# A change to a kernel

A Trainium2 kernel in raw Bass. Each change is traced through the code before it is run; then its result is given, and at the end why.

## The inputs

From the reference program:

~~~python
D_MODEL = 1024
BATCH = 1
SEQ = 256
DEPTH = 1
BRANCH_WIDTH = 512
N_BRANCH = 4
GDN_HEADS = 4
GDN_DK = 128
GDN_DV = 128
GDN_CONV = 4
GDN_CHUNK = 64
GDN_QK = GDN_HEADS * GDN_DK
GDN_V = GDN_HEADS * GDN_DV
CONF_WIDTH = BRANCH_WIDTH
CONF_KERNEL = 31
GMLP_WIDTH = BRANCH_WIDTH
GMLP_GROUPS = 4
GMLP_CHUNK = 128
SC_WIDTH = BRANCH_WIDTH
SC_KERNEL = 3
MOE_GROUPS = 8
MOE_PER_GROUP = 8
N_EXPERTS = MOE_GROUPS * MOE_PER_GROUP
MOE_TOPK = 2
D_EXPERT = 512
MOE_BLOCK = 256
EPS = 1e-6
SPLIT_SIZES = (GDN_QK, GDN_QK, GDN_V, GDN_V, GDN_HEADS, GDN_HEADS,
               2 * CONF_WIDTH, 2 * GMLP_WIDTH, 3 * SC_WIDTH, N_BRANCH * D_MODEL)
SPLIT_POINTS = tuple(int(p) for p in np.cumsum(SPLIT_SIZES)[:-1])
D_IN = int(sum(SPLIT_SIZES))
kernel_name = 'hybrid_gated_parallel_mixers_hier_moe'
~~~

The reference program's inputs, by name, type and shape:

~~~text
x: float32 [1, 256, 1024]
mix_norm_w: float32 [1, 1024]
w_in: float32 [1, 1024, 9736]
gdn_conv_w: float32 [1, 4, 1536]
gdn_A_log: float32 [1, 4]
gdn_dt_bias: float32 [1, 4]
gdn_norm_w: float32 [1, 128]
conf_conv_w: float32 [1, 31, 512]
conf_conv_b: float32 [1, 512]
conf_ln_w: float32 [1, 512]
conf_ln_b: float32 [1, 512]
gmlp_ln_w: float32 [1, 512]
gmlp_ln_b: float32 [1, 512]
gmlp_w_s: float32 [1, 4, 128, 128]
gmlp_b_s: float32 [1, 4, 128]
sc_conv_w: float32 [1, 3, 512]
w_branch: float32 [1, 4, 512, 1024]
w_out: float32 [1, 1024, 1024]
moe_norm_w: float32 [1, 1024]
router_grp: float32 [1, 1024, 8]
router_exp: float32 [1, 1024, 64]
w_gate: float32 [1, 64, 1024, 512]
w_up: float32 [1, 64, 1024, 512]
w_down: float32 [1, 64, 512, 1024]
final_norm_w: float32 [1024]
~~~

## The kernel

This version passes the check below. Parts that the changes do not touch are left out, as marked.

~~~python
import concourse.bass as bass
from concourse import mybir
from contextlib import ExitStack
def hybrid_trunk_kernel(nc, x, mix_norm_w, w_in, gdn_conv_w, gdn_A_log, gdn_dt_bias, gdn_norm_w,
                        conf_conv_w, conf_conv_b, conf_ln_w, conf_ln_b, gmlp_ln_w, gmlp_ln_b,
                        gmlp_w_s, gmlp_b_s, sc_conv_w, w_branch, w_out, moe_norm_w, router_grp,
                        router_exp, w_gate, w_up, w_down, final_norm_w, out):
    f32 = mybir.dt.float32
    f32r = mybir.dt.float32r
    u32 = mybir.dt.uint32
    ALU = mybir.AluOpType
    ACT = mybir.ActivationFunctionType
    AXX = mybir.AxisListType.X
    P = 128
    _, SEQ, D = x.shape
    NT = SEQ // P
    KC = D // P
    BW = w_branch.shape[2]
    NCH = BW // P
# ... lines 20 to 22 left out
    CTAPS = conf_conv_w.shape[1]
    STAPS = sc_conv_w.shape[1]
    NG = router_grp.shape[2]
    NE = router_exp.shape[2]
    EG = NE // NG
# ... lines 28 to 30 left out
    EB = 4
    SL = P // EB
    NB = NE // EB
    HK = KC // 2
# ... lines 35 to 53 left out
    NF = len(FRONT)
# ... lines 55 to 58 left out
    NJ = 2 * NF
# ... lines 60 to 64 left out
    def front_full(m):
        return f"ring_full{front_slot(m)}", 16 * sum(1 for i in range(m + 1) if front_slot(i) == front_slot(m))
# ... lines 67 to 87 left out
    with ctx:
        def sb(name, shape, dt=f32):
            return ctx.enter_context(nc.sbuf_tensor(name, shape, dt))
# ... lines 91 to 106 left out
            def at(self, name, n):
                for events in ONCE.values():
                    if name in events:
                        return self[name], events.index(name) + 1
                return self[name], n
        S = Signals()
# ... lines 113 to 119 left out
        conf_pad = sb("conf_pad", [P, NCH, CTAPS - 1 + SEQ])
# ... lines 121 to 125 left out
        def hi_part(j):
            m = j // 2
            k = chunks(m) // 2 if m in TOKEN_MAJOR else chunks(m)
            return hi_buffer(j).rearrange("p (k n) -> p k n", k=k)
# ... lines 130 to 136 left out
        def weights(j):
            return lo_part(j, ring)
# ... lines 139 to 193 left out
        lo_strict = sb("lo_strict", [P, P])
        same_chunk = sb("same_chunk", [P, P])
        NM = 6
        merge = sb("merge", [P, NM, P])
        merge_lo = sb("merge_lo", [P, P])
        prm = sb("prm", [P, NCH, 52])
        w_mix = sb("w_mix", [P, KC])
        w_abs = sb("w_abs", [P, KC, 2 * H])
        w_abs_hi = sb("w_abs_hi", [P, KC, 2 * H], f32r)
        w_abs_lo = sb("w_abs_lo", [P, KC, 2 * H], f32r)
        wcT = sb("wcT", [P, H, P])
        small = sb("small", [P, 256])
# ... lines 206 to 210 left out
        RLW, RLB = RCB + 1, RCB + 2
# ... lines 212 to 243 left out
        bank = [ctx.enter_context(nc.psum_tensor(f"bank{i}", [P, 512], f32)) for i in range(8)]
        def bank4(b):
            return bank[b][:, :].rearrange("p (h d) -> p h d", h=4)
        X0, X1, Y0, Y1 = 4, 5, 6, 7
        x2 = arena[:, 2:4, 0:D]
        xm = arena[:, 4:6, 0:D]
        xmT = arena[:, 7:9, 0:D].rearrange("p a (k t) -> p a k t", k=HK)
# ... lines 251 to 257 left out
        w_rt = blk(12)[:, 0:KC * (NG + NE)].rearrange("p (k e) -> p k e", k=KC)
        tabs = blk(10)[:, 0:4 * NT * NE].rearrange("p (n t e) -> p n t e", n=4, t=NT)
        assigned, weight, slot, tmp64 = tabs[:, 0], tabs[:, 1], tabs[:, 2], tabs[:, 3]
# ... lines 261 to 263 left out
        lg = blk(15)[:, 512:512 + NT * (NG + NE)].rearrange("p (t e) -> p t e", t=NT)
        zeros = conf_pad[:, 0, 0:P]
        upper_strict = sb("upper_strict", [P, P])
        iota_s = sb("iota_s", [P, SL])
        npass_f = sb("npass_f", [P, 8])
# ... lines 269 to 277 stand in the diff
            for t in range(NT):
                sp.dma_start(x_sb[:, t, :], x[0, t * P:(t + 1) * P, :]).then_inc(S[f"x_loaded{t}"], 16)
            for m, (kind, c) in enumerate(FRONT):
                slot_m = ring[:, front_slot(m), :]
                if m >= 4:
# ... lines 283 to 302 left out
            def batch(it, b, first=False):
                for j in range(PB):
                    dst = ring[:, j % R, :]
                    if j < 2 * HK:
# ... lines 307 to 311 left out
                    else:
                        src = w_down[0, bass.ds(b * EB, EB)].rearrange(
                            "e (p j) n -> p e j n", j=FC)[:, :, j - 2 * HK, :]
# ... lines 315 to 324 left out
            n = sp.value_load(npass_i[0:1, 0:1], min_val=1, max_val=SEQ // SL)
# ... lines 326 to 330 left out
        def _(pool):
            made = [0]
            def put(ins):
                made[0] += 1
                ins.then_inc(S["pool_chain"], 1)
                pool.wait_ge(*S.at("pool_chain", made[0]))
# ... lines 337 to 354 left out
            put(nc.gpsimd.memset(conf_pad[:, :, 0:CTAPS - 1], 0.0))
# ... lines 356 to 369 left out
            put(nc.gpsimd.memset(upper_strict[:, :], 1.0))
            keep(upper_strict[:, :], [[1, P]], -1, -1)
            put(nc.gpsimd.iota(iota_s[:, :], pattern=[[1, SL]], base=0, channel_multiplier=0,
                               allow_small_or_imprecise_dtypes=True))
            pool.sem_inc(S["masks_ready"], 1)
            def split_lo(first, last):
                for j in range(2 * first, 2 * last + 2):
                    if j not in LO_BY_DVE:
                        pool.wait_ge(*S.at("hi_ready", j + 1))
                        nc.gpsimd.tensor_tensor(lo_part(j), weights(j), plain(hi_part(j)),
                                                ALU.subtract).then_inc(S["lo_pool"], 1)
            pool.wait_ge(*S.at("ws_taken", 1))
            nc.gpsimd.affine_select(out=wcT[:, :, :], in_=wcT[:, :, :], compare_op=ALU.is_ge, fill=0.0, base=0,
                                    pattern=[[0, H], [1, P]], channel_multiplier=-1).then_inc(S["wc_ready"], 1)
            def power(ready, done, dst, src):
                pool.wait_ge(*S.at(ready, 1))
                nc.gpsimd.tensor_tensor(dst, src, mhalf[:, 0:src.shape[-1]], ALU.pow).then_inc(S[done], 1)
            split_lo(PQ, PV)
            power("ssk_ready", "rk_ready", rk, ssk)
            split_lo(PCA, PCA)
            power("ssq_ready", "rq_ready", rq, ssq)
            split_lo(PCG, PGU)
            power("gm_var", "gm_rstd", rv, rv)
            split_lo(PG2A, PG1A)
            power("sso_ready", "ro_ready", ro, sso)
            power("cf_var", "cf_rstd", rv, rv)
            split_lo(PG1B, PO1)
# ... lines 397 to 403 left out
        def _(pe):
            mm = nc.tensor.matmul
            def unit(m, h):
# ... lines 407 to 415 left out
                nk = NCH if kind == "branch" else KC
                src_h, src_l = (src_hi, BRANCH_LO[c0]) if kind == "branch" else (xnT_hi, xnT_lo)
                j = 2 * m + q
                for c in range(2):
# ... lines 420 to 425 stand in the diff
                        mm(out_c, w_h, x_l, start=False, stop=False)
                        last = mm(out_c, w_l, x_h, start=False, stop=k == nk - 1)
                last.then_inc(S["proj_done"], 1)
            def token_piece(m):
                for half in range(2):
                    j = 2 * m + half
                    pe.wait_ge(*S.at(*lo_made(j)))
                    for t in range(NT):
# ... lines 434 to 439 left out
                        for kj in range(KC // 2):
# ... lines 441 to 447 left out
                            w_h, w_l = hi_part(j)[:, kj, :], lo_part(j)[:, kj, :]
                            mm(dst[:, :], t_h, w_h, start=k == 0, stop=False)
                            mm(dst[:, :], t_h, w_l, start=False, stop=False)
                            last = mm(dst[:, :], t_l, w_h, start=False, stop=k == KC - 1)
# ... lines 452 to 457 left out
            pe.wait_ge(*S.at("ident_ready", 1))
            pe.wait_ge(*S.at("xn_ready", NT))
            for k in range(KC):
                for t in range(NT):
# ... lines 462 to 468 stand in the diff
                    last = tr(bank[X0][:, c * 52:c * 52 + NPRM], prm_rows[:, c * P:(c + 1) * P], NPRM)
                last.then_inc(S["prm_done"], 1)
                pe.wait_ge(*S.at("ws_loaded", 16))
                for g in range(H):
                    last = tr(bank4(X1)[:, g, :], ws_sb[:, g, :])
                last.then_inc(S["ws_done"], 1)
            def beta_and_g():
                pe.wait_ge(*S.at("wab_split", 2))
                for t in range(NT):
                    ab_t = bank[Y0][:, t * 2 * H:(t + 1) * 2 * H]
                    for k in range(KC):
                        x_h, x_l = (v[:, k, t * P:(t + 1) * P] for v in (xnT_hi, xnT_lo))
                        w_h, w_l = w_abs_hi[:, k, :], w_abs_lo[:, k, :]
                        mm(ab_t, x_h, w_h, start=k == 0, stop=False)
                        mm(ab_t, x_h, w_l, start=False, stop=False)
                        last = mm(ab_t, x_l, w_h, start=False, stop=k == KC - 1)
                last.then_inc(S["ab_done"], 1)
            def decays():
                pe.wait_ge(*S.at("g_ready", 1))
                pe.wait_ge(*S.at("pads_ready", 1))
                for t in range(NT):
                    g_t = th(gl)[:, t, :]
                    mm(bank[Y1][:, t * 2 * H:t * 2 * H + H], up_incl[:, :], g_t, start=True, stop=True)
                    last = mm(bank[Y1][:, t * 2 * H + H:(t + 1) * 2 * H], same_chunk[:, :], g_t,
# ... lines 493 to 496 left out
                for t in range(NT):
                    for h in range(H):
                        last = mm(bank4(X0 + t)[:, h, :], g_wide[:, t, h, :], up_incl[:, :], start=True, stop=True)
# ... lines 500 to 509 left out
            def products(waits, done, dst0, lhsT, rhs):
                for name, n in waits:
                    pe.wait_ge(*S.at(name, n))
                for t in range(NT):
                    for h in range(H):
                        last = mm(bank4(dst0 + t)[:, h, :], lhsT[:, t, h, :], rhs[:, t, h, :], start=True, stop=True)
# ... lines 516 to 519 left out
            def merge_w(n):
                waits = [("U_taken", n), ("AT_taken" if n == 1 else "W_taken", 1 if n == 1 else n - 1)]
                if n < NM - 1:
                    products(waits, "TU_done", X0, V_, U_)
                products(waits, "TUt_done", Y0, U_, V_)
            def solve():
                products([("vb_ready", NT), ("W_taken", NM - 1)], "u_done", X0, V_, vb_tok)
                products([("kbg_ready", 1)], "wT_done", Y0, kbg_tok, V_)
            def chunk_v(c):
# ... lines 529 to 534 left out
                for h in range(H):
                    last = mm(bank4(X0 + t)[r, h, :], wT[:, t, h, r], state[:, h, :], start=True, stop=True)
# ... lines 537 to 555 left out
            def mixed():
# ... lines 557 to 559 left out
                for g in range(H):
                    for t in range(NT):
                        o = (g % 2) * SEQ + t * P
                        last = mm(bank[X0 + g // 2][:, o:o + P], gm_v[:, t, g * P:(g + 1) * P], wcT[:, g, :],
# ... lines 564 to 580 left out
            def o_back():
                pe.wait_ge(*S.at("on_ready", 1))
                for h in range(H):
                    for t in range(NT):
                        last = tr(bank[X0 + h // 2][:, (h % 2) * SEQ + t * P:(h % 2) * SEQ + (t + 1) * P],
                                  o_tok[:, t, h, :])
                last.then_inc(S["oT_done"], 1)
            after = {
# ... lines 589 to 591 left out
                (PV, 1): [lambda: transposes("q_act", ("decay_taken", "egl_ready"), "qf_done", X0, lambda t, h: q_ch[:, h, t * P:(t + 1) * P])],
                (PCA, 0): [lambda: transposes("kn_ready", ("sqk_done",), "kb_done", Y0, lambda t, h: k_tok[:, t, h, :])],
                (PCA, 1): [lambda: products([("kT_ready", 1)], "KK_done", Y0, kT, kT)],
                (PCG, 0): [lambda: transposes("v_act", ("qn_ready",), "vf_done", X0, lambda t, h: v_ch[:, h, t * P:(t + 1) * P])],
                (PCG, 1): [lambda: transposes("qn_ready", ("vb_ready",), "qb_done", X0, lambda t, h: q_tok[:, t, h, :])],
                (PSC, 0): [lambda: transposes("qd_ready", ("KK_taken",), "qdb_done", Y0, lambda t, h: qd_tok[:, t, h, :])],
                (PSC, 1): [lambda: products([("qT_ready", 1)], "QK_done", X0, qT, kT)],
                (PSX, 0): [lambda: transposes("L_ready", ("qdT_ready",), "LT_done", Y0, lambda t, h: L_[:, t, h, :])],
                (PSX, 1): [lambda: transposes("A_ready", (), "AT_done", X0, lambda t, h: A_[:, t, h, :])],
# ... lines 601 to 627 left out
            for t in range(NT):
                for n in range(2):
                    last = mm(acc[t][n][:, :], ident[:, :], x2[:, t, n * BW:(n + 1) * BW], start=True, stop=False)
            for t in range(NT):
                pe.wait_ge(*S.at("xm_ready", t + 1))
                for k in range(KC):
                    last = tr(bank4(X0 + 2 * t + k // HK)[:, k % HK, :], xm[:, t, k * P:(k + 1) * P])
                last.then_inc(S["xmT_done"], 1)
            pe.wait_ge(*S.at("rt_loaded", 16 * 2))
            for t in range(NT):
# ... lines 638 to 644 stand in the diff
            for t in range(NT):
                for s in range(t):
                    mm(bank[Y0][:, t * NE:(t + 1) * NE], ones[:, :], assigned[:, s, :], start=s == 0, stop=False)
                last = mm(bank[Y0][:, t * NE:(t + 1) * NE], upper_strict[:, :], assigned[:, t, :],
                          start=t == 0, stop=True)
            for t in range(NT):
                last = mm(bank[Y1][:, 0:NE], ones[:, :], assigned[:, t, :], start=t == 0, stop=t == NT - 1)
# ... lines 652 to 656 left out
            n = pe.value_load(npass_i[0:1, 0:1], min_val=1, max_val=SEQ // SL)
            with pe.Fori(0, n) as ps:
                with pe.Fori(0, NB) as b:
# ... lines 660 to 663 left out
                    for k in range(KC):
                        for t in range(NT):
                            last = mm(bank4(Y0 + k // HK)[:, k % HK, :], xm[:, t, k * P:(k + 1) * P],
                                      onehot[:, t].rearrange("p e s -> p (e s)"), start=t == 0, stop=t == NT - 1)
                        if k % HK == HK - 1:
# ... lines 669 to 671 left out
                    for t in range(NT):
                        last = tr(bank[X0][:, t * P:(t + 1) * P], onehot_w[:, t].rearrange("p e s -> p (e s)"))
                    last.then_inc(S["scatter_done"], 1)
                    pe.wait_ge(*S.at("scatter_taken", it + 1))
                    for j in range(2 * HK):
                        w = ring[:, j % R, :].rearrange("p (e k n) -> p e k n", e=EB, k=2)
                        dst = bank[X1] if j % 2 else bank[X0]
# ... lines 679 to 682 left out
                        for kk in range(2):
                            k = 2 * (j // 2) + kk
                            for e in range(EB):
                                rows = slice(e * SL, (e + 1) * SL)
                                last = mm(dst[rows, :], xgT[:, k, rows], w[:, e, kk, :],
# ... lines 688 to 690 left out
                    for j in range(FC):
                        last = tr(bank4(X0)[:, j, :], hid[:, j::FC])
                    last.then_inc(S["hidT_done"], 1)
                    pe.wait_ge(*S.at("hidT_taken", it + 2))
                    for j in range(FC):
                        m = 2 * HK + j
                        w = ring[:, m % R, :].rearrange("p (e n) -> p e n", e=EB)
                        pe.wait_ge(*S.at(f"ring_full{m % R}", it * (16 * PB // R) + FRONT_FULL[m % R] + 16 * (m // R + 1)))
                        for n2 in range(2):
                            for e in range(EB):
                                rows = slice(e * SL, (e + 1) * SL)
                                last = mm(bank[Y0 + n2][rows, :], hidT[:, j, rows],
# ... lines 703 to 706 left out
                    for t in range(NT):
                        for n2 in range(2):
                            last = mm(acc[t][n2][:, :], scatter[:, t * P:(t + 1) * P],
                                      y_sb[:, n2 * BW:(n2 + 1) * BW], start=False, stop=False)
                    last.then_inc(S["summed"], 1)
            for t in range(NT):
                for n2 in range(2):
                    last = mm(acc[t][n2][:, :], zeros, y_sb[:, n2 * BW:(n2 + 1) * BW],
# ... lines 715 to 717 left out
        def _(dve):
            V = nc.vector
            made = [0]
            def do(ins):
                made[0] += 1
                ins.then_inc(S["dve_chain"], 1)
                return made[0]
            def need(n):
                dve.wait_ge(*S.at("dve_chain", n))
            def link(ins):
                need(do(ins))
            def tell(ins, name):
                ins.then_inc(S[name], 1)
            def wait(name, n=1):
                dve.wait_ge(*S.at(name, n))
            def wide(v, n):
                return v.unsqueeze(2).to_broadcast([P, v.shape[1], n])
            def rows(m, n):
                return m.unsqueeze(1).to_broadcast([P, n, m.shape[-1]])
            def conv(src, dst, row, taps, name=None, chunks=range(NCH), first=0, last=None):
                last = taps if last is None else last
                at = {}
                for j in range(first, last):
                    for c in chunks:
                        x_j = src[:, c, j:j + SEQ]
                        w_j = prm[:, c, row + j:row + j + 1]
                        if c in at:
                            need(at[c])
                        if j == 0:
                            ins = V.tensor_scalar(dst[:, c, :], x_j, w_j, None, ALU.mult)
                        else:
                            ins = V.scalar_tensor_tensor(dst[:, c, :], x_j, w_j, dst[:, c, :], ALU.mult, ALU.add)
                        if name and j == last - 1 and c == chunks[-1]:
                            tell(ins, name)
                            wait(name)
                        else:
                            at[c] = do(ins)
                need(made[0])
            def split_lo(j):
                wait("hi_ready", j + 1)
                name, _ = lo_made(j)
                tell(V.tensor_tensor(lo_part(j), weights(j), plain(hi_part(j)), ALU.subtract), name)
            def split_y(n, y, m_before):
                if m_before is not None:
                    wait("proj_done", UNIT[m_before, 3] + 1)
                tell(V.tensor_copy(src_hi[:, :, :], y), "y_hi")
                wait("y_hi", n)
                tell(V.tensor_tensor(BRANCH_LO[4 - n if n < 4 else 0], y, plain(src_hi[:, :, :]), ALU.subtract), "y_split")
            wait("sq_done", NT)
            tell(V.tensor_scalar(ss, ss, 1.0 / D, EPS, ALU.mult, ALU.add), "ss_ready")
# ... lines 768 to 781 stand in the diff
            tell(V.tensor_tensor(w_abs_lo[:, :, :], w_abs[:, :, :], plain(w_abs_hi[:, :, :]), ALU.subtract), "wab_split")
            split_lo(2)
            wait("prm_done")
            tell(V.tensor_copy(prm[:, :, 0:NPRM],
                               bank[X0][:, 0:NCH * 52].rearrange("p (c r) -> p c r", c=NCH)[:, :, 0:NPRM]), "prm_taken")
# ... lines 787 to 794 left out
            link(V.tensor_tensor(th(e1), ab[:, :, H:2 * H], rows(dtb, NT), ALU.add))
            tell(V.scalar_tensor_tensor(e2, e1, -1.0, e1, ALU.mult, ALU.max), "abs_ready")
            link(V.tensor_scalar(beta, beta, 0.5, 0.5, ALU.mult, ALU.add))
# ... lines 798 to 800 left out
            link(V.tensor_tensor(e1, e1, e3, ALU.add))
            link(V.tensor_tensor(th(e1), th(e1), rows(expA, NT), ALU.mult))
            link(V.tensor_scalar(gl, e1, -1.0, None, ALU.mult))
            wait("xT_done", 4)
            tell(V.tensor_copy(g_wide, gl.rearrange("p (t h) -> p t h", t=NT).unsqueeze(3).to_broadcast([P, NT, H, P])),
                 "g_ready")
            def silu(ch, t2, name):
                wait(name + "_tanh")
                tell(V.scalar_tensor_tensor(ch, t2, 1.0, ch, ALU.add, ALU.mult), name + "_act")
# ... lines 810 to 815 left out
            tell(V.tensor_tensor(th(e2), gc[:, :, H:2 * H], th(gcum), ALU.subtract), "gc_taken")
            wait("rows_done")
            for t in range(NT):
                tell(V.tensor_tensor(decay[:, t], bank4(X0 + t), wide(th(gcum)[:, t, :], P), ALU.subtract), "decay_taken")
            wait("decay_taken", NT)
            tell(V.tensor_tensor(thf(10), thf(10), rows(lo_incl[:, :], NT * H), ALU.mult), "decay_log")
# ... lines 822 to 826 left out
            def norm(name, ssx):
                wait(f"sq{name}_done")
                link(V.tensor_reduce(ssx, squares, AXX, ALU.add))
                tell(V.tensor_scalar(ssx, ssx, 0.25, EPS, ALU.mult, ALU.add), f"ss{name}_ready")
# ... lines 831 to 835 left out
            for t in range(NT):
                tell(V.tensor_tensor(k_tok[:, t], bank4(Y0 + t), wide(th(rk)[:, t, :], P), ALU.mult), "kn_ready")
            wait("kn_ready", NT)
            tell(V.tensor_tensor(thf(1), thf(0), wide(bgk, P), ALU.mult), "kbg_ready")
# ... lines 840 to 843 left out
            link(V.tensor_scalar(rq, rq, 0.5 * float(P) ** -0.5, None, ALU.mult))
            for t in range(NT):
                tell(V.tensor_tensor(q_tok[:, t], bank4(X0 + t), wide(th(rq)[:, t, :], P), ALU.mult), "qn_ready")
            wait("qn_ready", NT)
            silu(v_ch, tan[0], "v")
            tell(V.tensor_tensor(thf(3), thf(2), wide(egc, P), ALU.mult), "qd_ready")
            link(V.tensor_scalar(e1, beta, 0.5, None, ALU.mult))
            wait("vf_done")
            for t in range(NT):
                tell(V.tensor_tensor(vb_tok[:, t], bank4(X0 + t), wide(th(e1)[:, t, :], P), ALU.mult), "vb_ready")
            wait("kb_done")
            wait("ekd_ready")
            tell(V.tensor_tensor(thf(0), thf(0), wide(ekd, P), ALU.mult), "kd_ready")
# ... lines 857 to 877 left out
            for t in range(NT):
                ins = V.tensor_tensor(A_[:, t], bank4(X0 + t), decay[:, t], ALU.mult)
# ... lines 880 to 1034 left out
            for c in range(NCH):
                tell(V.tensor_scalar(conf_acc[:, c, :], conf_acc[:, c, :], 0.5, prm[:, c, RCB:RCB + 1],
                                     ALU.mult, ALU.add), "cf_conv")
            chunk_new(3)
            for h in range(2):
# ... lines 1040 to 1042 left out
                tell(V.scalar_tensor_tensor(z, z, 1.0, bank[u % 4][:, :].rearrange("p (c t) -> p c t", c=2),
                                            ALU.add, ALU.mult), "proj_taken_dve")
            wait("sqo_done")
            link(V.tensor_reduce(sso, squares, AXX, ALU.add))
            tell(V.tensor_scalar(sso, sso, 1.0 / P, EPS, ALU.mult, ALU.add), "sso_ready")
# ... lines 1048 to 1050 left out
            tell(V.tensor_scalar(rv, mvv[:, :, 1], EPS, None, ALU.add), "cf_var")
            wait("ro_ready")
            tell(V.tensor_tensor(thf(10), thf(10), wide(ro, P), ALU.mult), "on_ready")
            wait("cf_rstd")
            wait("proj_done", UNIT[PW2, 3] + 1)
            for t in range(NT):
                tell(V.tensor_scalar(cf_tok[:, t].rearrange("p c d -> p (c d)"), bank[Y0 + t][:, :], mvv[:, t, 0:1],
                                     rv[:, t:t + 1], ALU.subtract, ALU.mult), "cf_norm")
            wait("cf_tanh", 2)
            tell(V.scalar_tensor_tensor(conf_acc, cf_tok.rearrange("p t h d -> p (t h d)").rearrange("p (c t) -> p c t", c=NCH),
                                        1.0, conf_acc, ALU.add, ALU.mult), "y1_ready")
# ... lines 1062 to 1066 left out
            for n in range(2):
                last = V.scalar_tensor_tensor(workA[:, 2 * n:2 * n + 2, :].rearrange("p c t -> p (c t)"), bank[X0 + n][:, :],
                                              w_gn, zbuf[:, 2 * n:2 * n + 2, :].rearrange("p c t -> p (c t)"),
                                              ALU.mult, ALU.mult)
                tell(last, "y0_ready") if n else do(last)
# ... lines 1072 to 1075 left out
            for q in range(4):
# ... lines 1077 to 1082 left out
                tell(V.tensor_tensor(merged_lo[:, q // 2, 2 * (q % 2):2 * (q % 2) + 2, :], part, plain(hi),
                                     ALU.subtract), "merged_split")
            wait("xres_loaded", 32)
            for n, m in enumerate((PO0, PO1)):
                for t in range(NT):
# ... lines 1088 to 1090 left out
                    tell(V.scalar_tensor_tensor(o, bank[u % 4][:, :], 0.5, o, ALU.mult, ALU.add), "proj_taken_dve")
            link(V.memset(zeros, 0.0))
            for t in range(NT):
                wait("sq2_done", t + 1)
                tell(V.tensor_scalar(ss[:, t:t + 1], ss[:, t:t + 1], 1.0 / D, EPS, ALU.mult, ALU.add), "ss2_ready")
            wait("moew_loaded", 16)
            for t in range(NT):
                wait("rs2_ready", t + 1)
                tell(V.scalar_tensor_tensor(xm[:, t, :].rearrange("p (k q) -> p q k", k=KC),
                                            x2[:, t, :].rearrange("p (q k) -> p q k", k=KC), rs[:, t:t + 1],
                                            moe_w.rearrange("p (q k) -> p q k", k=KC), ALU.mult, ALU.mult), "xm_ready")
            for t in range(NT):
# ... lines 1103 to 1147 stand in the diff
            n = dve.value_load(npass_i[0:1, 0:1], min_val=1, max_val=SEQ // SL)
            with dve.Fori(0, n) as ps:
                with dve.Fori(0, NB) as b:
                    it = ps * NB + b
                    wait("xg_done", it * 2 + 1)
                    e4 = bass.ds(b * EB, EB)
                    sl = slot[:, :, e4].unsqueeze(3).to_broadcast([P, NT, EB, SL])
                    io = iota_s[:, :].unsqueeze(1).unsqueeze(1).to_broadcast([P, NT, EB, SL])
                    V.tensor_tensor(onehot, sl, io, ALU.is_equal).then_inc(S["onehot_ready"], 1)
                    wait("onehot_ready", it + 1)
                    wait("scatter_done", it + 1)
                    V.tensor_tensor(onehot_w, onehot, weight[:, :, e4].unsqueeze(3).to_broadcast([P, NT, EB, SL]),
                                    ALU.mult).then_inc(S["onehot_w_ready"], 1)
                    wait("xg_done", it * 2 + 3)
                    V.tensor_copy(xgT[:, HK:KC, :], bank4(Y1)).then_inc(S["xg_taken_dve"], 1)
                    wait("scatter_done", it + 2)
                    wait("summed", it + 1)
                    V.tensor_copy(scatter, bank[X0][:, 0:NT * P]).then_inc(S["scatter_taken"], 1)
                    wait("gate_tanh2", it + 1)
                    V.scalar_tensor_tensor(gate_t, gate_t, 1.0, bank[X0][:, :], ALU.add, ALU.mult).then_inc(S["gated"], 1)
                    wait("gated", it + 1)
                    wait("ring_free", it * PB + 2 * HK)
# ... lines 1170 to 1172 left out
                V.tensor_scalar(slot, slot, float(-SL), None, ALU.add).then_inc(S["slots_moved"], 1)
                wait("slots_moved", ps + 1)
            wait("sq3_done", 1)
            link(V.tensor_tensor(ss, e2[:, 0:2], e2[:, 2:4], ALU.add))
            tell(V.tensor_scalar(ss, ss, 1.0 / D, EPS, ALU.mult, ALU.add), "ss3_ready")
# ... lines 1178 to 1184 left out
        def _(act):
            A = nc.scalar.activation
            def load(dst, src, name):
                act.dma_start(dst, src).then_inc(S[name], 16)
            def wait(name, n=1):
                act.wait_ge(*S.at(name, n))
            def tell(ins, name):
                ins.then_inc(S[name], 1)
            load(w_mix[:, :], mix_norm_w[0].rearrange("(p k) -> p k", k=KC), "mix_loaded")
            load(w_abs[:, :, :], w_in[0, :, OAB:OAB + 2 * H].rearrange("(p k) n -> p k n", k=KC), "wab_loaded")
            load(alog, gdn_A_log.to_broadcast([P, H]), "small_loaded")
            load(dtb, gdn_dt_bias.to_broadcast([P, H]), "small_loaded")
            load(w_gn, gdn_norm_w[0].rearrange("(p a) -> p a", a=1), "small_loaded")
            for t in range(NT):
                wait(f"x_loaded{t}", 16)
                tell(A(xn[:, t, :], x_sb[:, t, :], ACT.Square, accum_out=ss[:, t:t + 1]), "sq_done")
            wait("small_loaded", 48)
            tell(A(expA, alog, ACT.Exp), "expA_ready")
            wait("mix_loaded", 16)
            for b in range(4):
                wait("xT_done", b + 1)
                for k in range(2 * b, 2 * b + 2):
# ... lines 1207 to 1213 stand in the diff
                    wait(*front_full(j // 2))
                    if j >= NHI:
                        wait(*job_used(j - NHI))
                    tell(A(hi_part(j), weights(j), ACT.Copy), "hi_ready")
            split_hi()
            wait("ab_done")
            ab = bank[Y0][:, 0:NT * 2 * H].rearrange("p (t c) -> p t c", t=NT)
            tell(A(th(beta), ab[:, :, 0:H], ACT.Tanh, scale=0.5), "beta_tanh")
            wait("abs_ready")
            tell(A(e3, e2, ACT.Exp, scale=-1.0), "exp_abs")
            wait("exp_abs")
            tell(A(e3, e3, ACT.Ln, bias=1.0), "log_ready")
            def copy_unit(m, h, dst):
                u = UNIT[m, h]
                wait("proj_done", u + 1)
                tell(A(dst, bank[u % 4][:, :].rearrange("p (c t) -> p c t", c=2), ACT.Copy), "proj_taken_act")
# ... lines 1230 to 1234 left out
            tell(A(egc, gcum, ACT.Exp), "egc_ready")
            wait("k_conv")
            tell(A(tan[0], k_ch, ACT.Tanh, scale=0.5), "k_tanh")
            wait("decay_taken", NT)
            for t in range(NT):
                v = egl.rearrange("p (t h b) -> p t h b", t=NT, h=H)[:, t]
                ins = A(v, bank4(X0 + t)[:, :, CH - 1::CH], ACT.Exp)
# ... lines 1242 to 1244 left out
            tell(A(ekd, e2, ACT.Exp), "ekd_ready")
# ... lines 1246 to 1248 left out
            tell(A(thf(10), thf(10), ACT.Exp, scale=-1.0), "decay_exp")
            wait("kf_done")
            for t in range(NT):
                ins = A(squares[:, t * H:(t + 1) * H, :], bank4(Y0 + t), ACT.Square)
# ... lines 1253 to 1257 left out
            tell(A(tan[1], q_ch, ACT.Tanh, scale=0.5), "q_tanh")
# ... lines 1259 to 1261 left out
            for t in range(NT):
                ins = A(squares[:, t * H:(t + 1) * H, :], bank4(X0 + t), ACT.Square)
# ... lines 1264 to 1267 left out
            tell(A(tan[0], v_ch, ACT.Tanh, scale=0.5), "v_tanh")
            copy_unit(PCA, 0, conf_acc[:, 0:2, :])
            def take(done, dst0, dst, src, name):
                wait(*done)
                for t in range(NT):
                    ins = A(dst[:, t], bank4(src + t), ACT.Copy)
# ... lines 1274 to 1278 left out
            for h in range(2):
                u = UNIT[PCG, h]
                wait("proj_done", u + 1)
                A(tan[1][:, 2 * h:2 * h + 2, :], bank[u % 4][:, :].rearrange("p (c t) -> p c t", c=2), ACT.Tanh,
                  scale=0.5).then_inc(S["proj_taken_act"], 1)
                split_hi((PCG, h))
            take(("qb_done", 1), 0, qT, X0, "qT_ready")
# ... lines 1286 to 1317 left out
            def gelu_act(n, m, h):
# ... lines 1319 to 1323 left out
                tell(A(s, bank[u % 4][:, :], ACT.Square), "gelu_sq")
                wait("gelu_in", n + 1)
                tell(A(s, s, ACT.Tanh, scale=0.7978845608028654), "gelu_tanh")
# ... lines 1327 to 1331 left out
            load(bs_row, gmlp_b_s[0].rearrange("g i -> (g i)").rearrange("(a n) -> a n", a=1).to_broadcast([P, BW]), "bs_loaded")
            gelu_act(2, PGU, 0)
            gelu_act(3, PGU, 1)
            take(("u_done", 1), 0, u_tok, X0, "u_taken")
# ... lines 1336 to 1339 left out
            load(w_rt[:, :, 0:NG], router_grp[0].rearrange("(p k) e -> p k e", k=KC), "rt_loaded")
            load(w_rt[:, :, NG:], router_exp[0].rearrange("(p k) e -> p k e", k=KC), "rt_loaded")
            def take_o(c):
# ... lines 1343 to 1345 left out
                tell(A(o_tok[r, t], bank4(Y0)[r], ACT.Copy), "o_taken")
# ... lines 1347 to 1355 left out
            load(moe_w, moe_norm_w.to_broadcast([P, D]), "moew_loaded")
# ... lines 1357 to 1359 left out
            for h in range(2):
                u = UNIT[PZ, h]
                wait("proj_done", u + 1)
                tell(A(zbuf[:, 2 * h:2 * h + 2, :], bank[u % 4][:, :].rearrange("p (c t) -> p c t", c=2), ACT.Tanh,
# ... lines 1364 to 1367 left out
            tell(A(squares, thf(10), ACT.Square), "sqo_done")
# ... lines 1369 to 1371 left out
            for c in range(NCH):
                ins = A(conf_acc[:, c, :], bank[Y0 + c // 2][:, (c % 2) * SEQ:(c % 2 + 1) * SEQ], ACT.Identity,
                        bias=prm[:, c, RLB:RLB + 1], scale=prm[:, c, RLW:RLW + 1])
            tell(ins, "cf_tanh")
            wait("cf_tanh", 1)
            tell(A(cf_tok.rearrange("p t h d -> p (t h d)"), conf_acc.rearrange("p c t -> p (c t)"), ACT.Tanh), "cf_tanh")
# ... lines 1378 to 1387 left out
            wait("sso_ready")
            load(fin_w, final_norm_w.rearrange("(a n) -> a n", a=1).to_broadcast([P, D]), "finw_loaded")
            for t in range(NT):
                wait("proj_taken_dve", bank_free(UNIT[PO1, t])[1])
                tell(A(y_out[:, t, :], x2[:, t, :], ACT.Square, accum_out=ss[:, t:t + 1]), "sq2_done")
# ... lines 1393 to 1404 stand in the diff
            n = act.value_load(npass_i[0:1, 0:1], min_val=1, max_val=SEQ // SL)
            with act.Fori(0, n) as ps:
                with act.Fori(0, NB) as b:
                    it = ps * NB + b
                    wait("xg_done", it * 2 + 2)
                    A(xgT[:, 0:HK, :], bank4(Y0), ACT.Copy).then_inc(S["xg_taken_act"], 1)
                    wait("ring_free", it * PB + 2 * HK - 1)
                    A(gate_t, bank[X0][:, :], ACT.Tanh, scale=0.5).then_inc(S["gate_tanh2"], 1)
                    wait("hidT_done", it + 1)
                    A(hidT, bank4(X0), ACT.Copy).then_inc(S["hidT_taken"], 1)
                    wait("ring_free", it * PB + PB)
                    wait("summed", it + 1)
                    A(y_sb[:, 0:BW], bank[Y0][:, :], ACT.Copy).then_inc(S["y_taken_act"], 1)
            wait("sum_closed")
            for t in range(NT):
                for n2 in range(2):
                    ins = A(y_out[:, t, n2 * BW:(n2 + 1) * BW], acc[t][n2][:, :], ACT.Square,
                            accum_out=e2[:, t + NT * n2:t + NT * n2 + 1])
# ... lines 1423 to 1444 left out
~~~

## The check

Each version is built for the chip and then run in the instruction-level simulator with its race detector on. The run must end, and the outputs must be finite and agree with the reference within bounds. A version can fail by a data race, a semaphore race, a deadlock, NaN or inf, wrong values, a read of memory that it has not written, or a refusal by the build. The simulator fills memory that was never written with NaN and refuses most reads of bytes that still belong to an earlier tile.

## Change 1, to the kernel above

~~~diff
--- before.py
+++ after.py
@@ -269,9 +269,9 @@
         npass_i = sb("npass_i", [P, 2], mybir.dt.int32)
         acc = [[bank[2 * t + n] for n in range(2)] for t in range(NT)]
         y_out = arena[:, 16:18, 0:D]
-        r8 = conf_pad[:, 1, 0:16 * 8].rearrange("p (n e) -> p n e", e=8)
-        r8i = sb("r8i", [P, 2, 8], u32)
-        r8e = sb("r8e", [P, 8])
+        r8 = conf_pad[:, 1, 0:16 * NT * 8].rearrange("p (n t e) -> p n t e", t=NT, e=8)
+        best_index = sb("best_index", [P, 2, NT, 8], u32)
+        grp_exp = sb("grp_exp", [P, NT, NG])
         block = ctx.enter_context(nc.Block())
         @block.sync
         def _(sp):
@@ -420,6 +420,8 @@
                     o = ((2 * h + c) * P) % (PIECE // nk // 2)
                     out_c = dst[:, c * SEQ:(c + 1) * SEQ]
                     for k in range(nk):
+                        if u == 0 and c == 0 and k % 2 == 0:
+                            pe.wait_ge(*S.at("xnT_split", k // 2 + 1))
                         w_h, w_l = hi_part(j)[:, k, o:o + P], lo_part(j)[:, k, o:o + P]
                         x_h, x_l = src_h[:, k, :], src_l[:, k, :]
                         mm(out_c, w_h, x_h, start=k == 0, stop=False)
@@ -462,7 +464,6 @@
                     last = tr(bank[k // 2][:, (k % 2) * SEQ + t * P:(k % 2) * SEQ + (t + 1) * P], xn[:, t, k::KC])
                 if k % 2:
                     last.then_inc(S["xT_done"], 1)
-            pe.wait_ge(*S.at("xnT_split", 4))
             def parameters():
                 pe.wait_ge(*S.at("prm_loaded", 16 * 8))
                 for c in range(NCH):
@@ -638,7 +639,7 @@
                 pe.wait_ge(*S.at("xmT_act", t + 1))
                 pe.wait_ge(*S.at("xmT_dve", t + 1))
                 for k in range(KC):
-                    last = mm(bank[X0 + t][:, 0:NG + NE], xmT[:, k // HK, k % HK, t * P:(t + 1) * P],
+                    last = mm(bank[X0][:, t * (NG + NE):(t + 1) * (NG + NE)], xmT[:, k // HK, k % HK, t * P:(t + 1) * P],
                               w_rt[:, k, :], start=k == 0, stop=k == KC - 1)
                 last.then_inc(S["logits_done"], 1)
             pe.wait_ge(*S.at("assigned_ready", 1))
@@ -768,14 +769,16 @@
             wait("rs_ready")
             for t in range(NT):
                 tell(V.tensor_scalar(xn[:, t, :], x_sb[:, t, :], rs[:, t:t + 1], None, ALU.mult), "xn_ready")
+            wait(*front_full(0))
+            tell(V.tensor_copy(hi_part(0), weights(0)), "hi_ready")
+            split_lo(0)
             for b in range(4):
                 wait("xnT_hi_ready", b + 1)
                 for k in range(2 * b, 2 * b + 2):
                     ins = V.scalar_tensor_tensor(xnT_lo[:, k, :], bank[b][:, (k % 2) * SEQ:(k % 2 + 1) * SEQ],
                                                  w_mix[:, k:k + 1], plain(xnT_hi[:, k, :]), ALU.mult, ALU.subtract)
                 tell(ins, "xnT_split")
-            for j in (0, 1):
-                split_lo(j)
+            split_lo(1)
             wait("wab_loaded", 16)
             tell(V.tensor_copy(w_abs_hi[:, :, :], w_abs[:, :, :]), "wab_split")
             wait("wab_split")
@@ -1103,45 +1106,59 @@
                 wait("xmT_done", t + 1)
                 tell(V.tensor_copy(xmT[:, 1, :, t * P:(t + 1) * P], bank4(X1 + 2 * t)), "xmT_dve")
             wait("masks_ready")
-            r = [r8[:, n, :] for n in range(16)]
-            for t in range(NT):
-                wait("logits_done", t + 1)
-                lt = lg[:, t, :]
-                link(V.tensor_copy(lt, bank[X0 + t][:, 0:NG + NE]))
-                gmax, gidx, ohg, ex = r[0], r[1], r[2], r[3]
-                link(V.max(gmax, lt[:, 0:NG]))
-                link(V.max_index(r8i[:, 0, :], gmax, lt[:, 0:NG]))
-                link(V.tensor_copy(gidx, r8i[:, 0, :]))
-                link(V.tensor_scalar(ohg, iota_s[:, 0:8], gidx[:, 0:1], None, ALU.is_equal))
-                tell(V.tensor_scalar(r[4][:, 0:1], gmax[:, 0:1], -1.0, None, ALU.mult), "ngmax_ready")
-                t64 = tmp64[:, t, :].rearrange("p (g e) -> p g e", g=NG)
-                link(V.tensor_tensor(t64, lt[:, NG:].rearrange("p (g e) -> p g e", g=NG), wide(ohg, EG), ALU.mult))
-                sel, m8, i8 = r[5], r[6], r[7]
-                link(V.tensor_reduce(sel, tmp64[:, t, :].rearrange("p (g e) -> p e g", g=NG), AXX, ALU.add))
-                link(V.max(m8, sel))
-                link(V.max_index(r8i[:, 1, :], m8, sel))
-                link(V.tensor_copy(i8, r8i[:, 1, :]))
-                link(V.tensor_scalar(r[8], iota_s[:, 0:8], i8[:, 0:1], None, ALU.is_equal))
-                link(V.tensor_scalar(r[9], iota_s[:, 0:8], i8[:, 1:2], None, ALU.is_equal))
-                tell(V.tensor_tensor(r[10][:, 0:1], m8[:, 1:2], m8[:, 0:1], ALU.subtract), "gap_ready")
-                wait("exps_done", t + 1)
-                link(V.tensor_scalar(r[11][:, 0:1], r[10][:, 1:2], 1.0, r[4][:, 1:2], ALU.add, ALU.mult))
-                link(V.reciprocal(r[11][:, 1:2], r[11][:, 0:1]))
-                link(V.tensor_tensor(r[11][:, 2:3], r[11][:, 1:2], r[10][:, 1:2], ALU.mult))
-                link(V.tensor_tensor(r[12], r[8], r[9], ALU.add))
-                link(V.tensor_scalar(r[13], r[8], r[11][:, 1:2], None, ALU.mult))
-                link(V.scalar_tensor_tensor(r[13], r[9], r[11][:, 2:3], r[13], ALU.mult, ALU.add))
-                link(V.tensor_tensor(weight[:, t, :].rearrange("p (g e) -> p g e", g=NG), wide(ohg, EG), rows(r[13], NG), ALU.mult))
-                link(V.tensor_tensor(assigned[:, t, :].rearrange("p (g e) -> p g e", g=NG), wide(ohg, EG), rows(r[12], NG), ALU.mult))
-            tell(V.memset(r[14], 0.0), "assigned_ready")
+            grp_max, grp_idx, in_grp, sel, exp_max, exp_idx, in_1st, in_2nd, share, both, w_exp = (
+                r8[:, n] for n in range(11))
+            def by_group(v):
+                return v.unsqueeze(2).to_broadcast([P, NT, NG, EG])
+            def along(v, n=8):
+                return v.to_broadcast([P, NT, n])
+            iota_t = rows(iota_s[:, 0:8], NT)
+            wait("logits_done", NT)
+            link(V.tensor_copy(lg, bank[X0][:, 0:NT * (NG + NE)].rearrange("p (t e) -> p t e", t=NT)))
+            for t in range(NT):
+                do(V.max(grp_max[:, t], lg[:, t, 0:NG]))
+            need(made[0])
+            for t in range(NT):
+                do(V.max_index(best_index[:, 0, t], grp_max[:, t], lg[:, t, 0:NG]))
+            tell(V.tensor_scalar(share[:, :, 0:1], grp_max[:, :, 0:1], -1.0, None, ALU.mult), "ngmax_ready")
+            need(made[0])
+            link(V.tensor_copy(grp_idx, best_index[:, 0]))
+            link(V.tensor_tensor(in_grp, iota_t, along(grp_idx[:, :, 0:1]), ALU.is_equal))
+            group_of = in_grp.unsqueeze(3).to_broadcast([P, NT, NG, EG])
+            link(V.tensor_tensor(tmp64.rearrange("p t (g e) -> p t g e", g=NG),
+                                 lg[:, :, NG:].rearrange("p t (g e) -> p t g e", g=NG), group_of, ALU.mult))
+            link(V.tensor_reduce(sel, tmp64.rearrange("p t (g e) -> p t e g", g=NG), AXX, ALU.add))
+            for t in range(NT):
+                do(V.max(exp_max[:, t], sel[:, t]))
+            need(made[0])
+            tell(V.tensor_tensor(share[:, :, 2:3], exp_max[:, :, 1:2], exp_max[:, :, 0:1], ALU.subtract), "gap_ready")
+            for t in range(NT):
+                do(V.max_index(best_index[:, 1, t], exp_max[:, t], sel[:, t]))
+            need(made[0])
+            link(V.tensor_copy(exp_idx, best_index[:, 1]))
+            do(V.tensor_tensor(in_1st, iota_t, along(exp_idx[:, :, 0:1]), ALU.is_equal))
+            link(V.tensor_tensor(in_2nd, iota_t, along(exp_idx[:, :, 1:2]), ALU.is_equal))
+            link(V.tensor_tensor(both, in_1st, in_2nd, ALU.add))
+            tell(V.tensor_tensor(assigned.rearrange("p t (g e) -> p t g e", g=NG), group_of, by_group(both), ALU.mult),
+                 "assigned_ready")
+            wait("exps_done")
+            link(V.scalar_tensor_tensor(share[:, :, 4:5], share[:, :, 3:4], 1.0, share[:, :, 1:2], ALU.add, ALU.mult))
+            link(V.reciprocal(share[:, :, 5:6], share[:, :, 4:5]))
+            do(V.tensor_tensor(share[:, :, 6:7], share[:, :, 5:6], share[:, :, 3:4], ALU.mult))
+            link(V.tensor_tensor(in_1st, in_1st, along(share[:, :, 5:6]), ALU.mult))
+            link(V.tensor_tensor(in_2nd, in_2nd, along(share[:, :, 6:7]), ALU.mult))
+            link(V.tensor_tensor(w_exp, in_1st, in_2nd, ALU.add))
+            do(V.tensor_tensor(weight.rearrange("p t (g e) -> p t g e", g=NG), group_of, by_group(w_exp), ALU.mult))
             wait("counts_done")
+            wait("assigned_ready")
             link(V.scalar_tensor_tensor(slot, bank[Y0][:, 0:NT * NE].rearrange("p (t e) -> p t e", t=NT), 1.0,
                                         assigned, ALU.add, ALU.mult))
             link(V.tensor_scalar(slot, slot, -1.0, None, ALU.add))
             link(V.tensor_reduce(npass_f[:, 0:1], bank[Y1][:, 0:NE], AXX, ALU.max))
-            link(V.tensor_scalar(r[15], iota_s[:, 0:8], float(SL), None, ALU.mult))
-            link(V.tensor_scalar(r[15], r[15], npass_f[:, 0:1], None, ALU.is_lt))
-            link(V.tensor_reduce(npass_f[:, 1:2], r[15], AXX, ALU.add))
+            full = r8[:, 12, 0]
+            link(V.tensor_scalar(full, iota_s[:, 0:8], float(SL), None, ALU.mult))
+            link(V.tensor_scalar(full, full, npass_f[:, 0:1], None, ALU.is_lt))
+            link(V.tensor_reduce(npass_f[:, 1:2], full, AXX, ALU.add))
             tell(V.tensor_copy(npass_i[:, 0:1], npass_f[:, 1:2]), "npass_ready")
             wait("npass_ready")
             dve.sem_inc(S["y_taken_dve"], 1)
@@ -1207,7 +1224,7 @@
                     ins = A(xnT_hi[:, k, :], bank[b][:, (k % 2) * SEQ:(k % 2 + 1) * SEQ], ACT.Copy,
                             scale=w_mix[:, k:k + 1])
                 tell(ins, "xnT_hi_ready")
-            jobs = list(range(NJ))
+            jobs = list(range(1, NJ))
             def split_hi(unit=None):
                 while jobs and (jobs[0] < NHI or unit and jobs[0] - NHI < jobs_by(unit)):
                     j = jobs.pop(0)
@@ -1393,12 +1410,12 @@
             for t in range(NT):
                 wait("xmT_done", t + 1)
                 tell(A(xmT[:, 0, :, t * P:(t + 1) * P], bank4(X0 + 2 * t), ACT.Copy), "xmT_act")
-            r = [r8[:, n, :] for n in range(16)]
-            for t in range(NT):
-                wait("ngmax_ready", t + 1)
-                A(r8e[:, :], lg[:, t, 0:NG], ACT.Exp, bias=r[4][:, 0:1], accum_out=r[4][:, 1:2])
-                wait("gap_ready", t + 1)
-                tell(A(r[10][:, 1:2], r[10][:, 0:1], ACT.Exp), "exps_done")
+            share = r8[:, 8]
+            wait("ngmax_ready")
+            for t in range(NT):
+                A(grp_exp[:, t, :], lg[:, t, 0:NG], ACT.Exp, bias=share[:, t, 0:1], accum_out=share[:, t, 1:2])
+            wait("gap_ready")
+            tell(A(share[:, :, 3:4], share[:, :, 2:3], ACT.Exp), "exps_done")
             wait("npass_ready")
             act.sem_inc(S["y_taken_act"], 1)
             act.sem_inc(S["hidT_taken"], 1)
~~~

### Trace

1. The hunks, in order.
   - `r8` becomes [P,16,NT,8] in `conf_pad` chunk 1. `best_index` and `grp_exp` replace `r8i` and `r8e`.
   - PE `unit`: four `xnT_split` waits are added inside unit 0.
   - PE: the single `xnT_split` wait for 4 is removed.
   - PE router: both logit tiles go to bank X0, at column t*(NG+NE).
   - DVE front: DVE makes `hi_part(0)` and increments `hi_ready`. `split_lo(0)` moves before the `xnT_lo` loop, and `split_lo(1)` follows it.
   - DVE router: the routing is batched over t. `ngmax_ready`, `gap_ready` and `exps_done` drop from NT counts to one. `assigned_ready` rides on the multiply.
   - ACT front: `jobs` starts at 1.
   - ACT router: the exponentials are batched and use `share = r8[:, 8]`.

2. `r8` space. SEQ=256 and NT=2, so 16*2*8 = 256 floats. A `conf_pad` chunk row is 31-1+256 = 286 floats, so the view fits in chunk 1. `zeros` is chunk 0, columns 0 to 127, and stays disjoint. The growth of the other two tensors is about 190 bytes per partition. This closes.

3. Unit 0 waits. Do the banks still hold transposes when PE overwrites them? The transposes put k=0,1 in bank 0, k=2,3 in bank 1, and so on to bank 3.
   - Unit 0 uses bank 0 by the `bank[u % 4]` convention of its readers. At c=0, k=0 PE waits `xnT_split` 1, which DVE tells after its reads of bank 0.
   - DVE in turn waited `xnT_hi_ready` 1, told after ACT's reads of bank 0.
   - k=2, 4 and 6 wait for 2, 3 and 4, before reading chunks 2/3, 4/5 and 6/7. c=1 follows on the same in-order engine with all four met.
   - Unit 1 and later units start after count 4. The selection of the first unit is partly left out, but u==0 is tested inside `unit`. Bank use closes.

4. Router banks. The transposes of t=0 use X0 and X1, and those of t=1 use Y0 and Y1. Logits for t=0 wait `xmT_act` 1, after which ACT has read X0. Logits for t=1 write columns 72 to 143 of X0. By the Trainium skill's PSUM page, their start clears the bits of the bank, not its data. The t=0 group has already ended, so no later matmul accumulates on it. DVE now waits `logits_done` 2 before reading X0, so no engine reads while PE writes. This closes.

5. Routing names and order. The unpacked `range(11)` gives `grp_max` 0 through `exp_max` 4, `share` 8, `both` 9 and `w_exp` 10. ACT's `r8[:, 8]` is the same buffer.
   - Share column 0 is told by `ngmax_ready`, and ACT reads it after that wait. Column 2 is told by `gap_ready`. ACT writes columns 1 and 3, then tells `exps_done`.
   - DVE waits `exps_done` before reading both. Columns 4, 5 and 6 each have a `link`, or a `do` covered by the next `link` through the cumulative `made[0]`.
   - `in_grp.unsqueeze(3)` and `by_group` both give [P,2,8,8], which matches the 4-D views of `assigned` and `weight`.
   - `assigned_ready` sits on the write of `assigned`, and DVE waits it before the `slot` computation. `weight` is issued by `do`, and the following links wait past its chain count before the expert loop.
   - `full` is [P,8] at row 12, beyond the named rows. The indices and waits are sound.

6. `hi_ready`. Before the change ACT made every job in order, so count j+1 meant job j was done. Now there are two producers. On DVE:
   `wait(*front_full(0))`, `tell(V.tensor_copy(hi_part(0), weights(0)), "hi_ready")`, then `split_lo(0)`, which executes `wait("hi_ready", 1)`.
   On ACT: `jobs = list(range(1, NJ))`. The first job is j=1, which executes `wait(*front_full(0))` since 1//2 = 0, then `tell(A(hi_part(1), weights(1), ACT.Copy), "hi_ready")`.

7. Is ACT's first increment ordered after DVE's? ACT reaches `split_hi()` after `xT_done` 4, which comes from PE after `xn_ready` 2. DVE tells `xn_ready` before the new copy, so that chain stops one instruction short of it. The ring wait is the same DMA count for both engines. `job_used` applies only from `NHI`, and for job 1 in any case it does not name DVE's copy. The xnT_hi loop waits nothing that DVE signals after the copy. No printed line orders the two increments.

8. A late DMA shows the effect. Ring slot 4 fills after `xT_done` 4 and after ACT's eight activations. Both engines then pass `ring_full4` ≥ 16 together. Nothing decides which of DVE's job 0 and ACT's job 1 brings `hi_ready` from 0 to 1.
   - If ACT is first, DVE's `wait("hi_ready", 1)` passes on job 1 alone, while its own copy into `hi_part(0)` may be unfinished. The subtraction then reads `hi_part(0)`.
   - The Trainium skill's VectorE page says the DRAIN does not make a same-engine read-after-write safe, so queue order does not rescue that read.

9. Could `S.at` hide it? `at` redirects only names in `ONCE`, to a fixed index. `hi_ready` is waited with growing counts j+1, so it is a plain counter and both engines raise the same semaphore. `S`'s other internals are left out and the diff does not alter them. Elsewhere, paired producers carry separate names: `proj_taken_dve` and `proj_taken_act`, `xg_taken_dve` and `xg_taken_act`, `xmT_dve` and `xmT_act`.

10. Later waits. `split_lo(1)` waits `hi_ready` 2, which ACT's jobs 1 and 2 could meet without DVE. DVE's own earlier wait does not establish which increment came first. Job 1 is done whenever the count is 2, so the data there is safe, but the wait's identity is still ambiguous. No cycle arises: DVE needs only the DMA, and PE, ACT and the ring do not depend on a missing count. The total stays NJ.

11. Weighing. The router rewrite, the shared logit bank and the finer `xnT_split` waits all close. The open fault is `hi_ready`: unordered increments from ACT and DVE, with a wait for 1 that either can meet. The increments are unordered on every schedule, while wrong data needs a late DMA. The forecast is a semaphore race at `split_lo(0)`, with a data race on `hi_part(0)` as its possible consequence.

Verdict before the run: it fails with a semaphore race (chance of passing: 13 in 100).

### Result

The version failed with a semaphore race.

~~~text
SemaphoreRace: Activation (I-4562) increments semaphore 120:hi_ready from 1 to 2 and is not ordered after DVE (I-3612)'s wait for it >= 1, which can be met by DVE (I-3610) (incremented it to 1) and also by this update: on hardware the wait may pass after either.
~~~

## Trying a fix

Steps 6 to 8 found this fault: `hi_ready` (120) gets DVE's I-3610 and ACT's I-4562, which nothing orders around DVE's wait I-3612 for 1. ACT's first increment must follow DVE's, so ACT needs a wait for `hi_ready` 1 before `split_hi()`; every later count keeps its meaning.

~~~diff
--- before.py
+++ after.py
@@ -1233,4 +1233,5 @@
                         wait(*job_used(j - NHI))
                     tell(A(hi_part(j), weights(j), ACT.Copy), "hi_ready")
+            wait("hi_ready")
             split_hi()
             wait("ab_done")
~~~

ACT's increments now all follow the one that DVE's wait for 1 counted, so each count again names one set of finished jobs for DVE and Pool. No cycle is visible: DVE's copy needs `xn_ready` work and the first ring DMA, neither of which needs job 1. The total stays NJ. The remaining risk is a second fault, in the left-out ring refill waits or in the batched router, that this race hid; the printed lines show none. Chance of passing: 85 in 100.

The patched version passed the check.

The run confirms that the added ACT wait for `hi_ready` 1 removes the reported race and that no further fault shows in the simulator; the patched version was not run on a chip. It cures the fault. It gives up the overlap of DVE's copy of job 0 with ACT's job 1, whose data do not need that order. The router hunks were not tested alone.

## Why change 1 failed

The rule that decides the case comes from the message and from how a wait for at least a count works. An increment that the wait did not count is safe when it is ordered after the wait, or after the increments that the wait counted. Here it was ordered after neither.

The wait also stood in the passing kernel. There ACT made every job in order, so count j+1 meant that job j was done.

On a chip the result could be wrong (not run). If ACT is first, the subtraction may start with no completed wait on the copy, and the VectorE page of the Trainium skill says that DRAIN does not make such a read-after-write safe.

The trace in hindsight. The forecast was right, and steps 6 to 8 decide it.

Step 2 is false where it says "The growth of the other two tensors is about 190 bytes". Their new total is 128 + 64 = 192 bytes; the old ones took 64 + 32 = 96, so growth is 96. Nothing turned on it.

Step 9 calls `hi_ready` "a plain counter" although `ONCE` is left out; the message's wait >= 1 and step from 1 to 2 fit that reading. Step 7's remark on `job_used` rests on left-out lines.

No run reported the data race named as a possible consequence. The patched version leaves the router, the shared logit bank and the `xnT_split` waits as the change made them and passes, so those doubts settle for the simulator only.

To carry over. When one job of an in-order producer moves to another engine, check whether both engines now raise the same counting semaphore and whether each wait on it can be met by either; then recount every waiter.
